# A change to a kernel

A Trainium2 kernel in Tile for eight cores. Each change is traced through the code before it is run; then its result is given, and at the end why.

## The inputs

From the reference program:

~~~python
D_MODEL = 1024
BATCH = 1
SEQ = 1024
DEPTH = 1
GRID_W = 64
CTX_LEN = 256
N_MOD = 9
D_FF = 2816
MLA_HEADS = 12
QK_NOPE = 64
QK_ROPE = 32
V_HEAD = 64
Q_RANK = 256
KV_RANK = 128
MLA_WIDTH = MLA_HEADS * V_HEAD
SSM_GROUPS = 16
SSM_CH = 16
SSM_WIDTH = SSM_GROUPS * SSM_CH
SSM_STATE = 64
D_MIX = MLA_WIDTH + SSM_WIDTH
D_IN = Q_RANK + KV_RANK + QK_ROPE + SSM_WIDTH
ROPE_BASE = 10000.0
ATTN_SCALE = (QK_NOPE + QK_ROPE) ** -0.5
Q_BLOCK = 128
EPS = 1e-6
DT_MIN = 1e-3
DT_MAX = 1e-1
kernel_name = "hymba_mla_s5_macaron_dit"
_first_inputs = setup_float32
_narrow_inputs = setup_float32
~~~

The reference program's inputs, by name, type and shape, before any split over the cores:

~~~text
x: bfloat16 [1, 1024, 1024]
c: bfloat16 [1, 1024]
ctx: bfloat16 [1, 256, 1024]
c_ctx: bfloat16 [1024]
w_mod: bfloat16 [1, 1024, 9216]
b_mod: bfloat16 [1, 9216]
g_ffn1: bfloat16 [1, 1024]
w_gu1: bfloat16 [1, 1024, 5632]
w_down1: bfloat16 [1, 2816, 1024]
g_mix: bfloat16 [1, 1024]
w_in: bfloat16 [1, 1024, 672]
g_cq: bfloat16 [1, 256]
w_uq: bfloat16 [1, 256, 1152]
g_ckv: bfloat16 [1, 128]
w_ukv: bfloat16 [1, 128, 1536]
lam_re: bfloat16 [1, 2, 16, 64]
lam_im: bfloat16 [1, 2, 16, 64]
log_dt: bfloat16 [1, 2, 16]
b_re: bfloat16 [1, 2, 16, 64, 16]
b_im: bfloat16 [1, 2, 16, 64, 16]
c_re: bfloat16 [1, 2, 16, 16, 64]
c_im: bfloat16 [1, 2, 16, 16, 64]
d_skip: bfloat16 [1, 256]
w_glu: bfloat16 [1, 256, 512]
g_mla_out: bfloat16 [1, 768]
g_ssm_out: bfloat16 [1, 256]
w_out: bfloat16 [1, 1024, 1024]
g_ffn2: bfloat16 [1, 1024]
w_gu2: bfloat16 [1, 1024, 5632]
w_down2: bfloat16 [1, 2816, 1024]
g_final: bfloat16 [1024]
~~~

## The kernel

This version passes the check below. Parts that the changes do not touch are left out, as marked.

~~~python
import math
from contextlib import ExitStack
import ml_dtypes
import numpy as np
import concourse.bass as bass
from concourse import mybir
F32 = mybir.dt.float32
BF = mybir.dt.bfloat16
F16 = mybir.dt.float16
ALU = mybir.AluOpType
ACTF = mybir.ActivationFunctionType
AX = mybir.AxisListType
# ... lines 13 to 47 left out
def kernel(tc, ins, outs):
    nc = tc.nc
    out = outs[0]
    V, S, PE, GP, SY = nc.vector, nc.scalar, nc.tensor, nc.gpsimd, nc.sync
    mm = PE.matmul
# ... lines 53 to 57 left out
    fl_d = nc.inline_tensor(fl_np, name="flag_tab")
    rm_d = nc.inline_tensor(rm_np, name="row_tab")
    id_d = nc.inline_tensor(np.eye(128, dtype=np.float16), name="ident_tab")
    pid_s = SY.partition_id()
    pid_a = S.partition_id()
# ... lines 63 to 72 left out
    P = ctx.enter_context(tc.tile_pool(name="persist", bufs=1))
# ... lines 74 to 76 left out
    PM = ctx_m.enter_context(tc.tile_pool(name="mixer", bufs=1))
    ctx_k = ExitStack()
    PK = ctx_k.enter_context(tc.tile_pool(name="mixer2", bufs=1))
    ctx_e = ExitStack()
    PR = ctx_e.enter_context(tc.tile_pool(name="early", bufs=1))
    PC = PR
    def psw(dtype=F32):
        return PS.tile([128, 2, 512], dtype, tag="w", bufs=2, name="psw")
    def pss(dtype=F32):
        return PS.tile([128, 512 if dtype == F32 else 1024], dtype, tag="s", bufs=3, name="pss")
    def pso():
        return PS.tile([128, 512], F32, tag="o", bufs=1, name="pso")
    c_sb = P.tile([128, 2, 8], BF, name="c_sb")
    bm = P.tile([128, 9], BF, name="bm")
    gains = P.tile([128, 4, 8], BF, name="gains")
    lam = PC.tile([128, 2, 2], BF, name="lam")
    ldt = PC.tile([128, 2], BF, name="ldt")
    bc = PC.tile([128, 2, 2, 16], BF, name="bc")
    cin = PC.tile([32, 2, 2, 64], BF, name="cin")
    dsk = PC.tile([16, 2], BF, name="dsk")
    small = PC.tile([128, 208], F32, name="small")
    ident16 = P.tile([128, 128], F16, name="ident16")
    flag = P.tile([128, 1], F16, name="flag")
    xr = PR.tile([128, 3, 1024], BF, name="xr")
    j_s = pid_s // 2
    f_s = pid_s % 2
    S.dma_start(out=c_sb[:, 0, :], in_=ins["c"][0, :].rearrange("(p k) -> p k", k=8))
    S.dma_start(out=c_sb[:, 1, :], in_=ins["c_ctx"][:].rearrange("(p k) -> p k", k=8))
    SY.dma_start(out=xr[:, 0:2, :], in_=ins["x"][0, bass.ds(j_s * 256, 256), :].rearrange("(t p) d -> p t d", p=128))
    SY.dma_start(out=xr[0:64, 2, :], in_=ins["ctx"][0, bass.ds(j_s * 64, 64), :])
    wm_v = ins["w_mod"][0].rearrange("(p k) n -> p k n", k=8)
    wmod = []
    def load_wmod(lo):
        t = RING.tile([128, 8, 384], BF, tag="ring", name=f"wmod{len(wmod)}")
        SY.dma_start(out=t[:], in_=wm_v[:, :, bass.ds(lo, 384)])
        wmod.append(t)
    load_wmod(pid_s * 384)
# ... lines 114 to 129 stand in the diff
    V.memset(epst[:], EPS)
    dumm = P.tile([128, 1], F32, name="dumm")
    ones = {}
    for n_ in (1024, 256, 128):
        ones[n_] = P.tile([128, 128], BF, name=f"ones{n_}")
        V.memset(ones[n_][:], 1.0 / n_)
    ss = P.tile([128, 3], F32, name="ss1")
    rs = P.tile([128, 3], F32, name="rs1")
    rt_ = P.tile([128, 3], F32, name="rt_")
# ... lines 139 to 154 stand in the diff
    V.tensor_tensor(scr2[:], xr[:, 1, :], xr[:, 1, :], ALU.mult)
    V.tensor_reduce(ss[:, 1:2], scr2[:], AX.X, ALU.add)
# ... lines 157 to 163 stand in the diff
            for k in range(8):
                mm(pm[:, 2 * i : 2 * i + 2], lhsT=tiles[i // 3][:, k, (i % 3) * 128 : (i % 3) * 128 + 128], rhs=sc[:, k, :], start=k == 0, stop=k == 7)
        mine = P.tile([128, n, 2], F32, name=f"mmine{n}")
        V.tensor_tensor(mine[:], pm[:, 0 : 2 * n].rearrange("p (i v) -> p i v", v=2), bm[:, b0 : b0 + n].unsqueeze(2).to_broadcast([128, n, 2]), ALU.add)
        got = P.tile([128, 8, n * 2], F32, name=f"mgot{n}")
        return mine, got
    mine, got = mod_part(3, wmod[0:1], 0)
    gate1[0] = mine[0:1, 0, 0:1]
    load_wg1(0)
    with tc.collective(replica_groups=G8, shared_outs=[got[:]], sems=1) as cc:
        (recv,) = cc.sems
        inc = cc.remote_dma_broadcast_einops(got[:], mine[:].rearrange("p i v -> p (i v)"), remote_sem=recv, repeat="R p x -> S p R x")
        cc.wait_inc(recv, inc, acquire=[got[:]])
    m0 = got[:].rearrange("p r x -> p (r x)").rearrange("p (m d v) -> p m d v", m=3, v=2)
    ident = P.tile([128, 128], BF, name="ident")
    dg = PR.tile([128, 3, 128], F16, name="dg")
# ... lines 180 to 190 stand in the diff
    def modpair(m, shift, scale, gi, name):
        a = P.tile([128, 8, 2], F32, name=name)
        V.tensor_scalar(a[:], m[:, scale], 1.0, None, ALU.add)
        V.tensor_tensor(a[:], a[:], gains[:, gi, :].unsqueeze(2).to_broadcast([128, 8, 2]), ALU.mult)
        return a, m[:, shift]
# ... lines 196 to 208 stand in the diff
    for i in range(2):
        load_wmod(3072 + pid_s * 768 + 384 * i)
        load_wg1(6 + 2 * i)
    SY.dma_start(out=bm[:, 3:9], in_=ins["b_mod"][0, bass.ds(pid_s * 768 + 3072, 768)].rearrange("(i p) -> p i", p=128))
    for a in range(2):
        ps_ = slice(64 * a, 64 * a + 64)
        g_ = pid_s + 8 * a
        for r, nm in enumerate(("b_re", "b_im")):
            SY.dma_start(out=bc[ps_, r, :, :], in_=ins[nm][0][:, bass.ds(g_, 1), :, :].rearrange("d g p c -> (g p) d c"))
        for r, nm in enumerate(("c_re", "c_im")):
            for d in range(2):
# ... lines 220 to 225 stand in the diff
        n = min(4, 11 - mm0)
# ... lines 227 to 234 stand in the diff
    SY.dma_start(out=gcq[:, 2:3], in_=ins["g_ckv"][0].rearrange("(k p) -> p k", p=128))
    ktab = PK.tile([32, 2, 160], F16, name="ktab")
    SY.dma_start(out=ktab[:], in_=kt_d[bass.ds(pid_s, 1)].rearrange("s p c n -> (s p) c n"))
    rmask = PK.tile([2, 160], F16, name="rmask")
    SY.dma_start(out=rmask[:], in_=rm_d[:])
    qtab = PK.tile([96, 2, 512], F16, name="qtab")
    SY.dma_start(out=qtab[:], in_=qt_d[bass.ds(f_s, 1)].rearrange("s p c n -> (s p) c n"))
    wuq = PK.tile([128, 2, 288], BF, name="wuq")
    SY.dma_start(out=wuq[:], in_=ins["w_uq"][0].rearrange("(k p) n -> p k n", p=128)[:, :, bass.ds(j_s * 288, 288)])
    wukv = PK.tile([128, 3, 128], BF, name="wukv")
    SY.dma_start(out=wukv[:].rearrange("p h n -> p (h n)"), in_=ins["w_ukv"][0][:, bass.ds(j_s * 384, 384)])
    gmix = PM.tile([128, 8], BF, name="gmixo")
    SY.dma_start(out=gmix[:, 0:6], in_=ins["g_mla_out"][0].rearrange("(k p) -> p k", p=128))
    SY.dma_start(out=gmix[:, 6:8], in_=ins["g_ssm_out"][0].rearrange("(k p) -> p k", p=128))
    SY.dma_start(out=gains[:, 2, :], in_=ins["g_ffn2"][0].rearrange("(k p) -> p k", p=128))
    SY.dma_start(out=gains[:, 3, :], in_=ins["g_final"][:].rearrange("(k p) -> p k", p=128))
# ... lines 251 to 286 left out
    bb = t2("bb", (128, 2, 2, 16))
    bt = t2("bt", (128, 2, 16))
    cc_ = t2("cc_", (128, 2, 2, 16))
    Eh = PC.tile([128, 2, 2, 8, 16], BF, name="Eh")
    Gh = PK.tile([128, 2, 2, 8, 16], BF, name="Gh")
    Wt = PC.tile([128, 2, 2, 8, 16], BF, name="Wt")
# ... lines 293 to 299 stand in the diff
        V.tensor_scalar(dst, tmp, MAGIC, MAGIC, ALU.add, ALU.subtract)
        V.tensor_tensor(dst, tmp, dst, ALU.subtract)
    def cprod(kind, X, outr, outi, negi):
        pr = pwc[:, :, 8 * kind : 8 * kind + 8].unsqueeze(3).to_broadcast([128, 2, 8, 16])
        pi = pws[:, :, 8 * kind : 8 * kind + 8].unsqueeze(3).to_broadcast([128, 2, 8, 16])
        xr_ = X[:, 0].unsqueeze(2).to_broadcast([128, 2, 8, 16])
        xi_ = X[:, 1].unsqueeze(2).to_broadcast([128, 2, 8, 16])
        u1 = PC.tile([128, 2, 8, 16], F32, tag="cp1", name="cp1")
        u2 = PC.tile([128, 2, 8, 16], F32, tag="cp2", name="cp2")
# ... lines 309 to 337 left out
    def s5_steps():
# ... lines 339 to 436 left out
        V.tensor_tensor(bb[:, 1], bc[:, 1], frb, ALU.mult)
# ... lines 438 to 440 left out
        V.tensor_tensor(bb[:, 1], bb[:, 1], bt[:], ALU.add)
        yield 0
        pt = pss(BF)
        for r in range(2):
            PE.transpose(pt[:, 32 * r : 32 * r + 32], cin[:, r].rearrange("q a p -> q (a p)"), ident[0:32, 0:32])
        V.tensor_copy(cc_[:].rearrange("p r d c -> p (r d c)"), pt[:, 0:64])
        yield 0
        yield from cprod(0, bb, Eh[:, 0], Eh[:, 1], False)
        yield from cprod(1, cc_, Gh[:, 0], Gh[:, 1], True)
        yield from cprod(2, cc_, Wt[:, 0], Wt[:, 1], True)
        for r in range(2):
            V.tensor_copy(Wp[:, r, 0, 7:15, :], Wt[:, r, 0])
# ... lines 453 to 459 stand in the diff
        for r in range(2):
# ... lines 461 to 489 stand in the diff
            if next(s5, 1):
                return
    K = [PK.tile([128, 1280], F16, name=f"K{h}") for h in range(3)]
    Q = [PK.tile([128, 512], F16, name=f"Q{h}") for h in range(3)]
    mz = [PK.tile([128, 4, 128], F16, name=f"mz{h}") for h in range(3)]
    Vt = PK.tile([128, 10, 3, 65], F16, name="Vt")
    wkr = PK.tile([128, 8, 2, 128], BF, name="wkr")
    wbT = PK.tile([128, 928], F16, name="wbT")
    bs = PK.tile([128, 160], F16, name="bs")
    for h in range(3):
        GP.memset(K[h][96:128, :], 0.0)
        GP.memset(K[h][96:97, :], 64.0)
        GP.memset(mz[h][:], 0.0)
    GP.memset(Vt[:, :, :, 64:65], 1.0)
# ... lines 504 to 511 stand in the diff
            V.tensor_scalar(idf[:], ident16[:], flag[:], None, ALU.mult)
        p_ = pss()
        if i < 4:
            t, k0 = i // 2, (i % 2) * 4
            for k in range(4):
                mm(p_[:, 128 * k : 128 * k + 128], lhsT=xr[:, t, 128 * (k0 + k) : 128 * (k0 + k) + 128], rhs=idf[:], start=True, stop=True)
            S.copy(xT[:, k0 : k0 + 4, 128 * t : 128 * t + 128], p_[:].rearrange("p (k n) -> p k n", k=4))
        else:
            for k in range(8):
                mm(p_[:, 64 * k : 64 * k + 64], lhsT=xr[0:64, 2, 128 * k : 128 * k + 128], rhs=idf[0:64, 0:64], start=True, stop=True)
            S.copy(xT[:, :, 256:320], p_[:].rearrange("p (k n) -> p k n", k=8))
    for m in range(11):
        ps = psw()
        ch, o = c1[m // 2], (m % 2) * 128
        for g in range(2):
            for k in range(8):
                mm(ps[:, g, 0:320], lhsT=ch[:, k, g, o : o + 128], rhs=hT[:, k, :], start=k == 0, stop=k == 7)
        sg = P.tile([128, 320], F32, tag="sg", bufs=2, name="sg")
        if m == 0:
# ... lines 531 to 538 stand in the diff
                (recv,) = cc.sems
                inc = cc.remote_dma_broadcast_einops(got[:], mine[:].rearrange("p i v -> p (i v)"), remote_sem=recv, repeat="R p x -> S p R x")
                cc.wait_inc(recv, inc, acquire=[got[:]])
            m1 = got[:].rearrange("p r x -> p (r x)").rearrange("p (m d v) -> p m d v", m=6, v=2)
        adv(8)
    psrc = PR.tile([128, 8, 8, 40], F16, name="psrc")
    pdst = PK.tile([128, 8, 8, 40], F16, name="pdst")
    for dt in range(8):
        ps = pss()
        for m in range(11):
            mm(ps[:, 0:320], lhsT=d1[m // 4][:, m % 4, dt * 128 : (dt + 1) * 128], rhs=act[:, m, :], start=m == 0, stop=m == 10)
# ... lines 550 to 555 stand in the diff
    wuq4 = wuq[:].rearrange("p k (h n) -> p k h n", h=3)
    wkr1 = wkr[:, :, 1, 0:32].rearrange("p k (i t) -> p k i t", t=2)
    wik = win[:, :, 384:416].rearrange("p k (i t) -> p k i t", t=2)
    GP.tensor_copy(wkr[:, :, 0, 0:32], win[:, :, 384:416])
    GP.tensor_scalar(wkr1[:, :, :, 0], wik[:, :, :, 1], -1.0, None, ALU.mult)
    GP.tensor_copy(wkr1[:, :, :, 1], wik[:, :, :, 0])
    for k in range(2):
# ... lines 563 to 565 left out
        GP.tensor_copy(wqr[:, k, 0, :].rearrange("p (h i) -> p h i", h=3), src)
        GP.tensor_scalar(dr[:, :, :, 0], srcp[:, :, :, 1], -1.0, None, ALU.mult)
        GP.tensor_copy(dr[:, :, :, 1], srcp[:, :, :, 0])
        GP.tensor_copy(wqn[:, k], wuq4[:, k, 0:2, 0:64])
    GP.tensor_copy(wkk[:], wukv[:, 0:2, 0:64])
    with tc.collective(replica_groups=G8, shared_outs=[pdst[:]], sems=1) as cc:
        (recv,) = cc.sems
        inc = cc.remote_dma_broadcast_einops(pdst[:], psrc[:], remote_sem=recv, rearrange="R p S d x -> S p R d x")
# ... lines 574 to 591 stand in the diff
    for k in range(8):
        mm(pw[0:2, 1, 0:160], lhsT=B216[:, k, :], rhs=win[:, k, 512:672], start=k == 0, stop=k == 7)
    pw2 = pss()
    for k in range(8):
        mm(pw2[0:2, 0:256], lhsT=B216[:, k, :], rhs=wkr[:, k].rearrange("p r n -> p (r n)"), start=k == 0, stop=k == 7)
    S.copy(wbT[0:2, 0:512], pw[0:2, 0, :])
    S.copy(wbT[0:2, 512:672], pw[0:2, 1, 0:160])
    S.copy(wbT[0:2, 672:928], pw2[0:2, 0:256])
# ... lines 600 to 602 left out
    PA = ctx_a.enter_context(tc.tile_pool(name="att", bufs=1))
    x1 = P.tile([128, 8, 160], F32, name="x1")
    pv = pdst[:].rearrange("p (j f) d i -> p f j d i", f=2)
    xA = PA.tile([128, 8, 160], F16, name="xA")
# ... lines 607 to 674 left out
    V.tensor_tensor(akr[:], ktr[:, 0, :], ktr[:, 1, :], ALU.add)
# ... lines 676 to 679 left out
    gk = PA.tile([128, 8, 160], F16, name="gk")
    gkr = PA.tile([32, 8, 160], F16, name="gkr")
    gq = PA.tile([128, 8, 256], F16, name="gq")
    udst = PA.tile([128, 8, 2, 20], BF, name="udst")
    with tc.collective(replica_groups=G8, shared_outs=[gk[:], gkr[:], gq[:], udst[:]], sems=4) as cc:
        s1, s2, s3, s4 = cc.sems
        i1 = cc.remote_dma_broadcast_einops(gk[:], agk[:], remote_sem=s1, repeat="R p x -> S p R x")
        i3 = cc.remote_dma_broadcast_einops(gq[:], agq[:].rearrange("p q n -> p (q n)"), remote_sem=s3, repeat="R p x -> S p R x")
        i2 = cc.remote_dma_broadcast_einops(gkr[:], akr[:], remote_sem=s2, repeat="R p x -> S p R x")
        cc.wait_inc(s1, i1, acquire=[gk[:]])
        cc.wait_inc(s3, i3, acquire=[gq[:]])
# ... lines 691 to 696 stand in the diff
    f_p = pid_p % 2
    cqm = [gqv[:, :, q, bass.ds(f_p * 64, 64)].rearrange("p r (t i) -> p t r i", t=4) for q in range(2)]
    pc = []
    for ci, (lo, hi) in enumerate(kch):
        p_ = pss()
        n = (hi - lo) * 160
        mm(p_[:, 0:n], lhsT=wkk[:].rearrange("p h n -> p (h n)"), rhs=gk[:, lo:hi, :], start=True, stop=True)
        pc.append(p_)
        c0 = lo * 160
        S.copy(K[0][0:64, c0 : c0 + n], p_[0:64, 0:n])
# ... lines 707 to 726 stand in the diff
    GP.tensor_copy(ckv[:], gk[:])
    ckvf = ckv[:].rearrange("p r n -> p (r n)")
    S.copy(Q[2][0:64, :], pq1[0:64, 1, :])
    V.tensor_tensor(Q[2][64:96, :], qr1[64:96, 0, :], qr1[64:96, 1, :], ALU.add)
    mx = PA.tile([128, 3, 4, 3], F32, name="mx")
    ao = PA.tile([128, 4, 192], F16, name="ao")
    def k2part(ci):
        lo, hi = kch[ci]
        n = (hi - lo) * 160
        p_ = pss()
        mm(p_[0:64, 0:n], lhsT=wukv[:, 2, 0:64], rhs=gk[:, lo:hi, :], start=True, stop=True)
        S.copy(K[2][0:64, lo * 160 : lo * 160 + n], p_[0:64, 0:n])
    def vpart(kt):
        p_ = pss()
        for i in range(2):
            mm(p_[:, 192 * i : 192 * i + 192], lhsT=ckvf[:, (kt + i) * 128 : (kt + i + 1) * 128], rhs=wukv[:, :, 64:128], start=True, stop=True)
        S.copy(Vt[:, kt : kt + 2, :, 0:64], p_[:, 0:384].rearrange("p (t h e) -> p t h e", t=2, h=3))
    def maxq(h, q):
        for ci, (lo, hi) in enumerate(ck):
# ... lines 746 to 759 stand in the diff
        for i in range(2):
            k = 2 * k2 + i
            mm(ps[:, i, :], lhsT=K[h][:, 128 * k : 128 * k + 128], rhs=Q[h][:], start=True, stop=True)
        pt_ = PA.tile([128, 2, 512], F16, tag="PT", bufs=8, name="PT")
        S.activation(pt_[:], ps[:], ACTF.Exp, scale=SCALE)
        PTs[h, k2] = pt_
    def pvq(h, q, po):
        for k in range(10):
            mm(po[:, 65 * q : 65 * q + 65], lhsT=PTs[h, k // 2][:, k % 2, 128 * q : 128 * q + 128], rhs=Vt[:, k, h, :], start=k == 0, stop=k == 9)
    def pvend(h, po):
        rc = PA.tile([128, 4, 1], F32, tag="rc", bufs=2, name="rc")
        pov = po[:, 0:260].rearrange("p (q e) -> p q e", q=4)
        V.reciprocal(rc[:], pov[:, :, 64:65])
        V.tensor_tensor(ao[:, :, 64 * h : 64 * h + 64], pov[:, :, 0:64], rc[:].to_broadcast([128, 4, 64]), ALU.mult)
    wout = PM.tile([128, 8, 1024], BF, name="wout")
    wglu = PM.tile([128, 2, 512], BF, name="wglu")
    V.tensor_copy(wglu[0:1, 0, 0:1], udst[0:1, 0, 0, 0:1])
    SY.dma_start(out=wglu[:], in_=ins["w_glu"][0].rearrange("(k p) n -> p k n", p=128))
    SY.dma_start(out=wout[:], in_=ins["w_out"][0].rearrange("(k p) n -> p k n", p=128))
# ... lines 779 to 799 left out
    vv = PA.tile([128, 2, 2, 160], F32, tag="vz", name="vv")
# ... lines 801 to 806 left out
    zdst = PM.tile([128, 8, 2, 16], BF, name="zdst")
    zz = None
    def scan1():
        for a in range(2):
            GP.tensor_copy(Ut[:, 0, a, 0:32].rearrange("p (j r) -> p r j", r=8), udst[:, :, a, 16:20])
            GP.tensor_copy(Ut[:, 0, a, 32:160].rearrange("p (j r k) -> p r j k", r=8, k=4), udst[:, :, a, 0:16].rearrange("p r (j k) -> p r j k", k=4))
            GP.tensor_copy(Ut[:, 1, a, 0:32], Ut[:, 0, a, 0:32][:, ::-1])
            GP.tensor_copy(Ut[:, 1, a, 32:160], Ut[:, 0, a, 32:160][:, ::-1])
    def scan2():
        for r in range(2):
            p_ = pss()
# ... lines 818 to 824 stand in the diff
        GP.tensor_tensor(wz[:, 1], cosT[:], vv[:, 1], ALU.mult)
        GP.tensor_tensor(wt[:], sinT[:], vv[:, 0], ALU.mult)
        GP.tensor_tensor(wz[:, 1], wz[:, 1], wt[:], ALU.subtract)
    sl = slice(31, 159)
    def scan3():
        zz = PA.tile([128, 2, 2, 160], F32, tag="vz", name="zz")
        for r in range(2):
            for d in range(2):
                V.tensor_tensor_scan(zz[:, r, d, :], r8[:, d : d + 1].to_broadcast([128, 160]), wz[:, r, d, :], 0.0, ALU.mult, ALU.add)
        for r in range(2):
            GP.tensor_tensor(ht[:], cosT[:, :, sl], zz[:, r, :, sl], ALU.mult)
            GP.tensor_tensor(hu[:], sinT[:, :, sl], zz[:, 1 - r, :, sl], ALU.mult)
            op = ALU.subtract if r == 0 else ALU.add
            GP.tensor_tensor(hs[:, r, 0, :], ht[:, 0], hu[:, 0], op)
            GP.tensor_tensor(hs[:, r, 1, :][:, ::-1], ht[:, 1], hu[:, 1], op)
    gy = PA.tile([128, 256], F32, name="gy")
    gt = PA.tile([128, 256], F32, name="gt")
    gh = PA.tile([128, 256], F32, name="gh")
    def scan4():
        py = psw()
        for a in range(2):
            o_ = py[:, a, 0:128]
            r_ = slice(64 * a, 64 * a + 64)
            mm(o_, lhsT=MT[:, a, :], rhs=Ut[:, 0, a, 32:160], start=True, stop=False)
            mm(o_, lhsT=DD[:, a, :], rhs=Ut[:, 0, a, 32:160], start=False, stop=False)
# ... lines 850 to 856 stand in the diff
    def scan5():
        S.activation(gh[:], gt[:], ACTF.Tanh, scale=math.sqrt(2 / math.pi))
        GP.tensor_scalar(gh[:], gh[:], 0.5, 0.5, ALU.mult, ALU.add)
        for a in range(2):
            GP.tensor_tensor(zsrc[:, :, a, :].rearrange("p s (j k) -> p j s k", k=4), gh[:, 128 * a : 128 * a + 128].rearrange("p (j s k) -> p j s k", j=4, s=8), gy[:, 128 * a : 128 * a + 128].rearrange("p (j s k) -> p j s k", j=4, s=8), ALU.mult)
        with tc.collective(replica_groups=G8, shared_outs=[zdst[:]], sems=1) as cc:
# ... lines 863 to 921 stand in the diff
    pvend(2, po)
    ar = PM.tile([64, 8, 192], F16, name="ar")
    with tc.collective(replica_groups=G8, shared_outs=[ar[:]], sems=1) as cc:
# ... lines 925 to 948 stand in the diff
    sa = PM.tile([64, 2], F32, name="sa")
    dga = PM.tile([64, 2, 64], F16, name="dga")
    ctx_a.close()
    ctx_k.close()
    ctx_t = ExitStack()
    PT2 = ctx_t.enter_context(tc.tile_pool(name="tail", bufs=1))
    RING2 = ctx_t.enter_context(tc.tile_pool(name="ring2", bufs=10))
    arv = ar[:].rearrange("p (h f) x -> p f h x", f=2)
    sj2 = PM.tile([64, 4, 192], F16, name="sj2")
    load2(6, RING2, gate=ar[0:1, 0, 0:1])
    S.activation(sj2[:], arv[:, 0], ACTF.Square, accum_out=sa[:, 0:1])
    S.activation(sj2[:], arv[:, 1], ACTF.Square, accum_out=sa[:, 1:2])
    S.activation(sa[:], sa[:], ACTF.Sqrt, bias=epst[0:64], scale=1.0 / 768)
    V.reciprocal(sa[:], sa[:])
    for f in range(2):
        V.tensor_scalar(dga[:, f, :], ident16[0:64, 0:64], sa[:, f : f + 1], None, ALU.mult)
    pt = psw()
    for t in range(6):
        for f in range(2):
            a_, b_ = (128 * t) // 192, (128 * t) % 192
            n1 = min(128, 192 - b_)
            mm(pt[0:n1, t // 4, 128 * (t % 4) + 64 * f : 128 * (t % 4) + 64 * f + 64], lhsT=arv[:, f, a_, b_ : b_ + n1], rhs=dga[:, f, :], start=True, stop=True)
            if n1 < 128:
                mm(pt[n1:128, t // 4, 128 * (t % 4) + 64 * f : 128 * (t % 4) + 64 * f + 64], lhsT=arv[:, f, a_ + 1, 0 : 128 - n1], rhs=dga[:, f, :], start=True, stop=True)
    for t in range(6):
        src = pt[:, t // 4, 128 * (t % 4) : 128 * (t % 4) + 128]
        if t % 2:
            S.mul(mix[:, t, :], src, gmixf[:, t : t + 1])
        else:
# ... lines 978 to 989 stand in the diff
    for k in range(8):
        mm(pn[:, 0:128], lhsT=ones[1024][:], rhs=sq2[:, k, :], start=k == 0, stop=k == 7)
    rs3 = PT2.tile([128, 128], F32, name="rs3")
    S.activation(rs3[:], pn[:, 0:128], ACTF.Sqrt, bias=epst[:])
# ... lines 994 to 1006 stand in the diff
        ps = psw()
        for g in range(2):
            for k in range(8):
                mm(ps[:, g, 0:128], lhsT=t[:, k, g, (m % 2) * 128 : (m % 2) * 128 + 128], rhs=h3[:, k, :], start=k == 0, stop=k == 7)
        sg = P.tile([128, 320], F32, tag="sg", bufs=2, name="sg2")
        S.activation(sg[:, 0:128], ps[:, 0, 0:128], ACTF.Silu)
# ... lines 1013 to 1015 left out
    S.activation(dumm[:], epst[:], ACTF.Sqrt)
    x3 = PT2.tile([128, 8, 128], F32, name="x3")
    pn = pso()
    for dt in range(8):
        ps = pss()
# ... lines 1021 to 1033 left out
    for h in range(2):
        pt = pss(BF)
# ... lines 1036 to 1050 left out
~~~

## The check

Each version is built for the chip and then run in the instruction-level simulator with its race detector on. The run must end, and the outputs must be finite and agree with the reference within bounds. A version can fail by a data race, a semaphore race, a deadlock, NaN or inf, wrong values, a read of memory that it has not written, or a refusal by the build. The simulator fills memory that was never written with NaN and refuses most reads of bytes that still belong to an earlier tile. Tile gives a tile its slot at its first write; tiles of one tag take their slots in the order in which the code first writes them, while other ready work may be reordered; a deadlock over slots is found when the kernel is built. The race detector takes semaphore waits and drains, with what follows from them, as order. Queue order serves between TensorE's matmuls and transposes, except in the row-tile case below; on another engine it does not order a compute instruction's write after an earlier compute instruction's read, whatever the distance. It also counts as data races, when nothing orders them, two engines on one PSUM bank and 32-partition quadrant, reads included; two matmuls from different row tiles of one tiling mode into one bank and quadrant; and two Pool instructions in which different Q7 cores both read or both write the same 16 partitions, the cores being counted from each operand's start partition. A wait on an engine's compute instruction covers its earlier compute instructions. Most reads of SBUF or PSUM bytes last written under another tensor's name are refused, padding included.

## Change 1, to the kernel above

~~~diff
--- before.py
+++ after.py
@@ -114,16 +114,17 @@
     S.dma_start(out=bm[:, 0:3], in_=ins["b_mod"][0, bass.ds(pid_a * 384, 384)].rearrange("(i p) -> p i", p=128))
     S.dma_start(out=gains[:, 0, :], in_=ins["g_ffn1"][0].rearrange("(k p) -> p k", p=128))
     S.dma_start(out=ident16[:], in_=id_d[:])
+    S.dma_start(out=flag[:], in_=fl_d[bass.ds(pid_a % 2, 1)].rearrange("s p -> p s"))
     wg1 = ins["w_gu1"][0].rearrange("(k p) (g n) -> p k g n", p=128, g=2)
     c1 = []
     gate1 = [None]
     def load_wg1(m0):
         w = min(2, 11 - m0) * 128
         t = RING.tile([128, 8, 2, 256], BF, tag="ring", name=f"wg1_{m0}")
-        if gate1[0] is not None:
-            V.tensor_copy(t[0:1, 0, 0, 0:1], gate1[0])
-            gate1[0] = None
         for g in range(2):
+            if g and gate1[0] is not None:
+                V.tensor_copy(t[0:1, 0, 1, 0:1], gate1[0])
+                gate1[0] = None
             SY.dma_start(out=t[:, :, g, 0:w], in_=wg1[:, :, g, bass.ds(f_s * 1408 + m0 * 128, w)])
         c1.append(t)
     epst = P.tile([128, 1], F32, name="epst")
@@ -139,16 +140,11 @@
     V.memset(ss[:], 1.0)
     Wp = PC.tile([128, 2, 2, 15, 16], BF, name="Wp")
     GP.memset(Wp[:], 0.0)
-    Bp = PC.tile([128, 2, 2, 240], BF, name="Bp")
-    GP.memset(Bp[:], 0.0)
+    Bp = PC.tile([128, 2, 2, 16], BF, name="Bp")
+    selw = PC.tile([16, 240], BF, name="selw")
+    GP.memset(selw[:], 0.0)
     sc = P.tile([128, 8, 2], F16, name="sc")
     S.activation(sc[:].rearrange("p k v -> p v k"), c_sb[:], ACTF.Silu)
-    for a in range(2):
-        ps_ = slice(64 * a, 64 * a + 64)
-        g_ = pid_a + 8 * a
-        for r, nm in enumerate(("lam_re", "lam_im")):
-            S.dma_start(out=lam[ps_, r, :], in_=ins[nm][0][:, bass.ds(g_, 1), :].rearrange("d g p -> p (d g)"))
-        S.dma_start(out=ldt[ps_, :], in_=ins["log_dt"][0][:, bass.ds(g_, 1)].rearrange("d g -> g d").to_broadcast([64, 2]))
     scr = PR.tile([128, 1024], BF, name="scr")
     scr2 = PR.tile([128, 1024], BF, name="scr2")
     S.activation(scr[:], xr[:, 0, :], ACTF.Square, accum_out=ss[:, 0:1])
@@ -157,7 +153,18 @@
     S.activation(scr[0:64, :], xr[0:64, 2, :], ACTF.Square, accum_out=ss[0:64, 2:3])
     V.tensor_scalar(ss[:], ss[:], 1.0 / 1024, EPS, ALU.mult, ALU.add)
     newton(rs[:], ss[:], rt_[:])
-    mgot = []
+    xT = PR.tile([128, 8, 320], BF, name="xT")
+    idf = PR.tile([128, 128], F16, name="idf")
+    V.tensor_scalar(idf[:], ident16[:], flag[:], None, ALU.mult)
+    for t in range(2):
+        p_ = psw()
+        for k in range(8):
+            mm(p_[:, k // 4, 128 * (k % 4) : 128 * (k % 4) + 128], lhsT=xr[:, t, 128 * k : 128 * k + 128], rhs=idf[:], start=True, stop=True)
+        S.copy(xT[:, :, 128 * t : 128 * t + 128], p_[:].rearrange("p b (k n) -> p (b k) n", k=4))
+    p_ = pss()
+    for k in range(8):
+        mm(p_[:, 64 * k : 64 * k + 64], lhsT=xr[0:64, 2, 128 * k : 128 * k + 128], rhs=idf[0:64, 0:64], start=True, stop=True)
+    S.copy(xT[:, :, 256:320], p_[:].rearrange("p (k n) -> p k n", k=8))
     def mod_part(n, tiles, b0):
         pm = pss()
         for i in range(n):
@@ -180,11 +187,10 @@
     for t in range(3):
         n = 128 if t < 2 else 64
         V.tensor_scalar(dg[0:n, t, :], ident16[0:n, :], rs[0:n, t : t + 1], None, ALU.mult)
-    pt0 = [pss(), pss()]
-    pt1 = [pss(), pso()]
-    for t, pts in ((0, pt0), (1, pt1)):
-        for k in range(8):
-            mm(pts[k // 4][:, (k % 4) * 128 : (k % 4) * 128 + 128], lhsT=xr[:, t, 128 * k : 128 * k + 128], rhs=dg[:, t, :], start=True, stop=True)
+    pt0 = [pss(), pss(), pss(), pso()]
+    for k in range(8):
+        for t in range(2):
+            mm(pt0[k // 2][:, 256 * (k % 2) + 128 * t : 256 * (k % 2) + 128 * t + 128], lhsT=xr[:, t, 128 * k : 128 * k + 128], rhs=dg[:, t, :], start=True, stop=True)
     pt2 = psw()
     for k in range(8):
         mm(pt2[:, 0, 64 * k : 64 * k + 64], lhsT=xr[0:64, 2, 128 * k : 128 * k + 128], rhs=dg[0:64, 2, 0:64], start=True, stop=True)
@@ -196,13 +202,23 @@
     A1, B1 = modpair(m0, 0, 1, 0, "A1")
     hT = PR.tile([128, 8, 320], F16, name="hT")
     for k in range(8):
-        V.tensor_scalar(hT[:, k, 0:128], pt0[k // 4][:, (k % 4) * 128 : (k % 4) * 128 + 128], A1[:, k, 0:1], B1[:, k, 0:1], ALU.mult, ALU.add)
-        S.activation(hT[:, k, 128:256], pt1[k // 4][:, (k % 4) * 128 : (k % 4) * 128 + 128], ACTF.Identity, scale=A1[:, k, 0:1], bias=B1[:, k, 0:1])
-        V.tensor_scalar(hT[:, k, 256:320], pt2[:, 0, 64 * k : 64 * k + 64], A1[:, k, 1:2], B1[:, k, 1:2], ALU.mult, ALU.add)
+        px = pt0[k // 2][:, 256 * (k % 2) : 256 * (k % 2) + 256]
+        pc_ = pt2[:, 0, 64 * k : 64 * k + 64]
+        if k % 2 == 0:
+            V.tensor_scalar(hT[:, k, 0:256], px, A1[:, k, 0:1], B1[:, k, 0:1], ALU.mult, ALU.add)
+            S.activation(hT[:, k, 256:320], pc_, ACTF.Identity, scale=A1[:, k, 1:2], bias=B1[:, k, 1:2])
+        else:
+            S.activation(hT[:, k, 0:256], px, ACTF.Identity, scale=A1[:, k, 0:1], bias=B1[:, k, 0:1])
+            V.tensor_scalar(hT[:, k, 256:320], pc_, A1[:, k, 1:2], B1[:, k, 1:2], ALU.mult, ALU.add)
     V.tensor_copy(ident[:], ident16[:])
     gm1 = P.tile([128, 8, 2], F32, name="gm1")
     V.tensor_scalar(gm1[:], m0[:, 2], 8.0, None, ALU.mult)
-    SY.dma_start(out=flag[:], in_=fl_d[bass.ds(f_s, 1)].rearrange("s p -> p s"))
+    for a in range(2):
+        ps_ = slice(64 * a, 64 * a + 64)
+        g_ = pid_s + 8 * a
+        for r, nm in enumerate(("lam_re", "lam_im")):
+            SY.dma_start(out=lam[ps_, r, :], in_=ins[nm][0][:, bass.ds(g_, 1), :].rearrange("d g p -> p (d g)"))
+        SY.dma_start(out=ldt[ps_, :], in_=ins["log_dt"][0][:, bass.ds(g_, 1)].rearrange("d g -> g d").to_broadcast([64, 2]))
     SY.dma_start(out=small[:], in_=small_d[:])
     load_wg1(2)
     load_wg1(4)
@@ -220,6 +236,8 @@
                 SY.dma_start(out=cin[16 * d : 16 * d + 16, r, a, :], in_=ins[nm][0, d, bass.ds(g_, 1), :, :].rearrange("g c p -> (g c) p"))
         SY.dma_start(out=dsk[:, a : a + 1], in_=ins["d_skip"][0, bass.ds(pid_s * 16 + 128 * a, 16)].unsqueeze(1))
     load_wg1(10)
+    win = PK.tile([128, 8, 672], BF, name="win")
+    SY.dma_start(out=win[:], in_=ins["w_in"][0].rearrange("(k p) n -> p k n", p=128))
     wd1v = ins["w_down1"][0]
     d1 = []
     for mm0 in range(0, 11, 4):
@@ -227,8 +245,6 @@
         t = RING.tile([128, 4, 1024], BF, tag="ring", name=f"wd1_{mm0}")
         SY.dma_start(out=t[:, 0:n, :], in_=wd1v[bass.ds(f_s * 1408 + mm0 * 128, n * 128), :].rearrange("(m p) d -> p m d", p=128))
         d1.append(t)
-    win = PK.tile([128, 8, 672], BF, name="win")
-    SY.dma_start(out=win[:], in_=ins["w_in"][0].rearrange("(k p) n -> p k n", p=128))
     SY.dma_start(out=gains[:, 1, :], in_=ins["g_mix"][0].rearrange("(k p) -> p k", p=128))
     gcq = PK.tile([128, 3], BF, name="gcq")
     SY.dma_start(out=gcq[:, 0:2], in_=ins["g_cq"][0].rearrange("(k p) -> p k", p=128))
@@ -293,7 +309,9 @@
     ET = PK.tile([128, 2, 2, 128], BF, name="ET")
     MT = PK.tile([128, 2, 128], BF, name="MT")
     sel = PC.tile([16, 128], BF, name="sel")
-    dcol = PC.tile([128, 2], F32, name="dcol")
+    dcol = PK.tile([128, 2], F32, name="dcol")
+    Ts = PC.tile([16, 2, 240], BF, name="Ts")
+    selw = PC.tile([16, 240], BF, name="selw")
     DD = PK.tile([128, 2, 128], BF, name="DD")
     def frac(dst, src, tmp, add=0.0):
         V.tensor_scalar(tmp, src, add, None, ALU.add)
@@ -453,7 +471,11 @@
             yield 0
             V.tensor_copy(Wp[:, r, 1, 0:8, :], Wt[:, r, 1])
             yield 0
-        V.tensor_copy(Bp[:, :, :, 112:128], bb[:])
+        V.tensor_copy(Bp[:], bb[:])
+        yield 0
+        V.tensor_copy(sel[:].rearrange("q (n c) -> q n c", n=8), ident[0:16, 0:16].unsqueeze(1).to_broadcast([16, 8, 16]))
+        yield 0
+        V.tensor_copy(selw[:, 112:128], ident[0:16, 0:16])
         yield 0
         yield 1
     def s5_pe():
@@ -461,29 +483,22 @@
             pt = pss(BF)
             for d in range(2):
                 PE.transpose(pt[:, d * 128 : d * 128 + 128], Eh[:, r, d].rearrange("p n c -> p (n c)"), ident[:])
-            V.tensor_copy(ET[:, r].rearrange("p d n -> p (d n)"), pt[:, 0:256])
+            S.copy(ET[:, r].rearrange("p d n -> p (d n)"), pt[:, 0:256])
+        for a in range(2):
+            r_ = slice(64 * a, 64 * a + 64)
+            pm = pss()
+            for d in range(2):
+                for r in range(2):
+                    mm(pm[0:16, 0:240], lhsT=Bp[r_, r, d, :], rhs=Wp[r_, r, d].rearrange("p b c -> p (b c)"), start=d + r == 0, stop=d + r == 2)
+            S.copy(Ts[:, a, :], pm[0:16, 0:240])
+        pmd = pss()
+        mm(pmd[:, 0:2], lhsT=sel[:], rhs=dsk[:], start=True, stop=True)
+        S.copy(dcol[:], pmd[:, 0:2])
         for a in range(2):
             pm = pss()
-            r_ = slice(64 * a, 64 * a + 64)
-            n = 0
             for tp in range(8):
-                for d in range(2):
-                    for r in range(2):
-                        mm(
-                            pm[:, 0:128],
-                            lhsT=Bp[r_, r, d, 112 - 16 * tp : 240 - 16 * tp],
-                            rhs=Wp[r_, r, d].rearrange("p b c -> p (b c)")[:, (7 - tp) * 16 : (7 - tp) * 16 + 128],
-                            start=n == 0,
-                            stop=n == 31,
-                        )
-                        n += 1
-            V.tensor_copy(MT[:, a, :], pm[:, 0:128])
-        V.tensor_copy(sel[:].rearrange("q (n c) -> q n c", n=8), ident[0:16, 0:16].unsqueeze(1).to_broadcast([16, 8, 16]))
-        pm = pss()
-        mm(pm[:, 0:2], lhsT=sel[:], rhs=dsk[:], start=True, stop=True)
-        V.tensor_copy(dcol[:], pm[:, 0:2])
-        for a in range(2):
-            V.tensor_scalar(DD[:, a, :], ident[:], dcol[:, a : a + 1], None, ALU.mult)
+                mm(pm[:, 0:128], lhsT=selw[:, 112 - 16 * tp : 240 - 16 * tp], rhs=Ts[:, a, (7 - tp) * 16 : (7 - tp) * 16 + 128], start=tp == 0, stop=tp == 7)
+            S.copy(MT[:, a, :], pm[:, 0:128])
     s5 = s5_steps()
     def adv(n):
         for _ in range(n):
@@ -504,8 +519,6 @@
     GP.memset(wkr[:], 0.0)
     GP.memset(wbT[:], 0.0)
     GP.memset(bs[:], 0.0)
-    xT = PR.tile([128, 8, 320], BF, name="xT")
-    idf = PR.tile([128, 128], F16, name="idf")
     act = PR.tile([128, 11, 320], F16, name="act1")
     def raw_transpose(i):
         if i == 0:
@@ -531,8 +544,6 @@
             s5_exps()
         S.activation(sg[:], ps[:, 0, 0:320], ACTF.Silu)
         V.scalar_tensor_tensor(act[:, m, :], sg[:], 1.0 / 16, ps[:, 1, 0:320], ALU.mult, ALU.mult)
-        if 2 <= m < 7:
-            raw_transpose(m - 2)
         if m == 5:
             mine, got = mod_part(6, wmod[1:3], 3)
             with tc.collective(replica_groups=G8, shared_outs=[got[:]], sems=1) as cc:
@@ -550,6 +561,12 @@
         V.scalar_tensor_tensor(psrc[:, :, dt, 0:32], ps[:, 0:256].rearrange("p (s i) -> p s i", i=32), gm1[:, dt, 0:1], xT[:, dt, 0:256].rearrange("p (s i) -> p s i", i=32), ALU.mult, ALU.add)
         V.scalar_tensor_tensor(psrc[:, :, dt, 32:40], ps[:, 256:320].rearrange("p (s i) -> p s i", i=8), gm1[:, dt, 1:2], xT[:, dt, 256:320].rearrange("p (s i) -> p s i", i=8), ALU.mult, ALU.add)
         adv(8)
+        if dt == 4:
+            A2, B2 = modpair(m1, 0, 1, 1, "A2")
+            B216 = PK.tile([128, 8, 2], F16, name="B216")
+            V.tensor_copy(B216[:], B2)
+            gcqf = PK.tile([128, 3], F32, name="gcqf")
+            V.tensor_copy(gcqf[:], gcq[:])
     wqr = PK.tile([128, 2, 2, 96], BF, name="wqr")
     wkk = PK.tile([128, 2, 64], BF, name="wkk")
     wqn = PK.tile([128, 2, 2, 64], BF, name="wqn")
@@ -574,18 +591,6 @@
         cc.wait_inc(recv, inc, acquire=[pdst[:]])
     S.activation(dumm[:], epst[:], ACTF.Sqrt)
     adv(1000)
-    A2, B2 = modpair(m1, 0, 1, 1, "A2")
-    A3, B3 = modpair(m1, 3, 4, 2, "A3")
-    gm3 = P.tile([128, 8, 2], F32, name="gm3")
-    V.tensor_scalar(gm3[:], m1[:, 5], 0.5, None, ALU.mult)
-    B216 = PK.tile([128, 8, 2], F16, name="B216")
-    V.tensor_copy(B216[:], B2)
-    gcqf = PK.tile([128, 3], F32, name="gcqf")
-    V.tensor_copy(gcqf[:], gcq[:])
-    gfin = P.tile([128, 8], F32, name="gfin")
-    V.tensor_copy(gfin[:], gains[:, 3, :])
-    gmixf = PM.tile([128, 8], F32, name="gmixf")
-    V.tensor_copy(gmixf[:], gmix[:])
     pw = psw()
     for k in range(8):
         mm(pw[0:2, 0, :], lhsT=B216[:, k, :], rhs=win[:, k, 0:512], start=k == 0, stop=k == 7)
@@ -691,6 +696,15 @@
         i4 = cc.remote_dma_broadcast_einops(udst[:].rearrange("p r a k -> p r (a k)"), usrc[:].rearrange("p t a k -> p t (a k)"), remote_sem=s4, rearrange="R (S c) t x -> S (t c) R x", sizes={"c": 16})
         cc.wait_inc(s2, i2, acquire=[gkr[:]])
         cc.wait_inc(s4, i4, acquire=[udst[:]])
+    A3, B3 = modpair(m1, 3, 4, 2, "A3")
+    gm3 = P.tile([128, 8, 2], F32, name="gm3")
+    V.tensor_scalar(gm3[:], m1[:, 5], 0.5, None, ALU.mult)
+    gfin = P.tile([128, 8], F32, name="gfin")
+    V.tensor_copy(gfin[:], gains[:, 3, :])
+    gmixf = PM.tile([128, 8], F32, name="gmixf")
+    V.tensor_copy(gmixf[:], gmix[:])
+    for a in range(2):
+        V.tensor_scalar(DD[:, a, :], ident[:], dcol[:, a : a + 1], None, ALU.mult)
     ck = [(0, 480), (480, 960), (960, 1280)]
     kch = [(0, 3), (3, 6), (6, 8)]
     gqv = gq[:].rearrange("p r (q n) -> p r q n", q=2)
@@ -707,20 +721,20 @@
         V.tensor_copy(K[1][0:64, c0 : c0 + n], p_[64:128, 0:n])
     pq1 = psw()
     pq2 = psw()
-    for q in range(2):
-        mm(pq1[:, 0, :], lhsT=wqn[:, q].rearrange("p h n -> p (h n)"), rhs=cqm[q], start=q == 0, stop=q == 1)
     for r in range(2):
         for q in range(2):
             mm(pq2[0:96, r, :], lhsT=wqr[:, q, r, :], rhs=cqm[q], start=q == 0, stop=q == 1)
     for q in range(2):
+        mm(pq1[:, 0, :], lhsT=wqn[:, q].rearrange("p h n -> p (h n)"), rhs=cqm[q], start=q == 0, stop=q == 1)
+    for q in range(2):
         mm(pq1[0:64, 1, :], lhsT=wuq4[:, q, 2, 0:64], rhs=cqm[q], start=q == 0, stop=q == 1)
     S.copy(Q[0][0:64, :], pq1[0:64, 0, :])
-    qr1 = PA.tile([96, 2, 512], F32, name="qr1")
+    qr1 = PA.tile([96, 2, 512], F16, name="qr1")
     V.tensor_tensor(qr1[:], pq2[0:96], qtab[:], ALU.mult)
     V.tensor_tensor(Q[0][64:96, :], qr1[0:32, 0, :], qr1[0:32, 1, :], ALU.add)
-    for h in range(2):
+    V.tensor_copy(K[0][64:96, :].rearrange("p (r n) -> p r n", r=8), gkr[:])
+    for h in range(1, 3):
         GP.tensor_copy(K[h][64:96, :].rearrange("p (r n) -> p r n", r=8), gkr[:])
-    V.tensor_copy(K[2][64:96, :].rearrange("p (r n) -> p r n", r=8), gkr[:])
     S.copy(Q[1][0:64, :], pq1[64:128, 0, :])
     V.tensor_tensor(Q[1][64:96, :], qr1[32:64, 0, :], qr1[32:64, 1, :], ALU.add)
     ckv = PA.tile([128, 8, 160], F16, name="ckv")
@@ -746,14 +760,15 @@
             p_ = pss()
             mm(p_[:, 0 : hi - lo], lhsT=Q[h][0:96, 128 * q : 128 * q + 128], rhs=K[h][0:96, lo:hi], start=True, stop=True)
             V.tensor_reduce(mx[:, h, q, ci : ci + 1], p_[:, 0 : hi - lo], AX.X, ALU.max)
-    def maxend(h):
+    def mxA(h):
         m_ = PA.tile([128, 4], F32, tag="m1", bufs=2, name="m_")
         V.tensor_reduce(m_[:], mx[:, h], AX.X, ALU.max)
         V.tensor_scalar(mz[h][:, :, 96:97], m_[:].unsqueeze(2), -1.0 / 64, None, ALU.mult)
+    def mxB(h):
         p_ = pss()
         for q in range(4):
             mm(p_[:, 128 * q : 128 * q + 128], lhsT=mz[h][:, q, :], rhs=ident16[:], start=True, stop=True)
-        V.tensor_copy(Q[h][96:128, :], p_[96:128, :])
+        S.copy(Q[h][96:128, :], p_[96:128, :])
     PTs = {}
     def sk(h, k2):
         ps = psw()
@@ -818,7 +833,7 @@
             for d in range(2):
                 for a in range(2):
                     mm(p_[64 * a : 64 * a + 64, 160 * d : 160 * d + 160], lhsT=ET[:, r, d, 64 * a : 64 * a + 64], rhs=Ut[:, d, a, :], start=True, stop=True)
-            V.tensor_copy(vv[:, r].rearrange("p d n -> p (d n)"), p_[:, 0:320])
+            S.copy(vv[:, r].rearrange("p d n -> p (d n)"), p_[:, 0:320])
         GP.tensor_tensor(wz[:, 0], cosT[:], vv[:, 0], ALU.mult)
         GP.tensor_tensor(wt[:], sinT[:], vv[:, 1], ALU.mult)
         GP.tensor_tensor(wz[:, 0], wz[:, 0], wt[:], ALU.add)
@@ -850,7 +865,7 @@
             for d in range(2):
                 for r in range(2):
                     mm(o_, lhsT=Gh[r_, r, d].rearrange("p n c -> p (n c)"), rhs=hs[r_, r, d, :], start=False, stop=d == 1 and r == 1)
-        V.tensor_copy(gy[:].rearrange("p (a n) -> p a n", a=2), py[:, :, 0:128])
+        S.copy(gy[:].rearrange("p (a n) -> p a n", a=2), py[:, :, 0:128])
         GP.tensor_tensor(gt[:], gy[:], gy[:], ALU.mult)
         GP.tensor_scalar(gt[:], gt[:], 0.044715, 1.0, ALU.mult, ALU.add)
         GP.tensor_tensor(gt[:], gt[:], gy[:], ALU.mult)
@@ -863,59 +878,84 @@
             (recv,) = cc.sems
             inc = cc.remote_dma_broadcast_einops(zdst[:].rearrange("p t a k -> p t (a k)"), zsrc[:].rearrange("p s a k -> p s (a k)"), remote_sem=recv, rearrange="R (t c) S x -> S (R c) t x", sizes={"c": 16})
             cc.wait_inc(recv, inc, acquire=[zdst[:]])
-    for q in range(4):
-        maxq(0, q)
-    maxend(0)
+    mix = PM.tile([128, 8, 128], BF, name="mix")
+    tg = PA.tile([128, 256], F32, name="tg")
+    gl = PA.tile([128, 2, 128], F32, name="gl")
+    sqg = PA.tile([128, 2, 128], BF, name="sqg")
+    rg = PA.tile([128, 128], F32, name="rg")
+    pn_g = [None]
+    def glu1():
+        pg = psw()
+        for m in range(4):
+            for a in range(2):
+                mm(pg[:, m // 2, 128 * (m % 2) : 128 * (m % 2) + 128], lhsT=wglu[:, a, 128 * m : 128 * m + 128], rhs=zdst[:, :, a, :], start=a == 0, stop=a == 1)
+        S.activation(tg[:], pg[:, 1, 0:256], ACTF.Tanh, scale=0.5)
+        V.tensor_scalar(tg[:], tg[:], 0.5, 0.5, ALU.mult, ALU.add)
+        V.tensor_tensor(gl[:].rearrange("p a n -> p (a n)"), tg[:], pg[:, 0, 0:256], ALU.mult)
+        V.tensor_tensor(sqg[:], gl[:], gl[:], ALU.mult)
+        pn_g[0] = pn = pss()
+        for a in range(2):
+            mm(pn[:, 0:128], lhsT=ones[256][:], rhs=sqg[:, a, :], start=a == 0, stop=a == 1)
+        S.activation(rg[:], pn[:, 0:128], ACTF.Copy)
+    maxq(0, 0)
+    k2part(0)
     scan1()
-    k2part(0)
-    maxq(1, 0)
+    maxq(0, 1)
     k2part(1)
-    maxq(1, 1)
+    vpart(0)
+    maxq(0, 2)
     k2part(2)
-    scan2()
-    maxq(1, 2)
-    sk(0, 0)
-    maxq(1, 3)
-    sk(0, 1)
-    maxend(1)
-    vpart(0)
-    sk(0, 2)
     vpart(2)
-    sk(0, 3)
+    maxq(0, 3)
+    mxA(0)
     vpart(4)
-    maxq(2, 0)
-    sk(0, 4)
     vpart(6)
     vpart(8)
+    scan2()
+    mxB(0)
+    maxq(1, 0)
+    sk(0, 0)
+    maxq(1, 1)
+    sk(0, 1)
+    maxq(1, 2)
+    scan3()
+    sk(0, 2)
+    maxq(1, 3)
+    mxA(1)
+    sk(0, 3)
+    sk(0, 4)
+    mxB(1)
+    maxq(2, 0)
     po = pso()
+    pvq(0, 0, po)
+    sk(1, 0)
+    scan4()
     maxq(2, 1)
-    scan3()
-    sk(1, 0)
-    pvq(0, 0, po)
+    pvq(0, 1, po)
+    sk(1, 1)
     maxq(2, 2)
-    sk(1, 1)
-    pvq(0, 1, po)
+    pvq(0, 2, po)
+    sk(1, 2)
+    scan5()
     maxq(2, 3)
-    sk(1, 2)
-    pvq(0, 2, po)
-    maxend(2)
+    mxA(2)
     pvq(0, 3, po)
     sk(1, 3)
     pvend(0, po)
-    scan4()
     sk(1, 4)
-    sk(2, 0)
-    scan5()
+    mxB(2)
     po = pso()
     pvq(1, 0, po)
+    sk(2, 0)
+    pvq(1, 1, po)
     sk(2, 1)
-    pvq(1, 1, po)
+    pvq(1, 2, po)
     sk(2, 2)
-    pvq(1, 2, po)
-    sk(2, 3)
     pvq(1, 3, po)
     pvend(1, po)
+    sk(2, 3)
     sk(2, 4)
+    glu1()
     po = pso()
     for q in range(4):
         pvq(2, q, po)
@@ -925,24 +965,8 @@
         (recv,) = cc.sems
         inc = cc.remote_dma_broadcast_einops(ar[:], ao[:], remote_sem=recv, rearrange="R (S i) q x -> S (q i) R x", sizes={"i": 16})
         cc.wait_inc(recv, inc, acquire=[ar[:]])
-    mix = PM.tile([128, 8, 128], BF, name="mix")
-    pg = psw()
-    for m in range(4):
-        for a in range(2):
-            mm(pg[:, m // 2, 128 * (m % 2) : 128 * (m % 2) + 128], lhsT=wglu[:, a, 128 * m : 128 * m + 128], rhs=zdst[:, :, a, :], start=a == 0, stop=a == 1)
-    tg = PA.tile([128, 256], F32, name="tg")
-    S.activation(tg[:], pg[:, 1, 0:256], ACTF.Tanh, scale=0.5)
     S.activation(dumm[:], epst[:], ACTF.Sqrt)
-    V.tensor_scalar(tg[:], tg[:], 0.5, 0.5, ALU.mult, ALU.add)
-    gl = PA.tile([128, 2, 128], F32, name="gl")
-    V.tensor_tensor(gl[:].rearrange("p a n -> p (a n)"), tg[:], pg[:, 0, 0:256], ALU.mult)
-    sqg = PA.tile([128, 2, 128], BF, name="sqg")
-    V.tensor_tensor(sqg[:], gl[:], gl[:], ALU.mult)
-    pn = pss()
-    for a in range(2):
-        mm(pn[:, 0:128], lhsT=ones[256][:], rhs=sqg[:, a, :], start=a == 0, stop=a == 1)
-    rg = PA.tile([128, 128], F32, name="rg")
-    S.activation(rg[:], pn[:, 0:128], ACTF.Sqrt, bias=epst[:])
+    S.activation(rg[:], rg[:], ACTF.Sqrt, bias=epst[:])
     V.reciprocal(rg[:], rg[:])
     for a in range(2):
         V.scalar_tensor_tensor(mix[:, 6 + a, :].rearrange("p (k t) -> p t k", t=8), gl[:, a, :].rearrange("p (t k) -> p t k", t=8), gmixf[:, 6 + a : 7 + a], rg[:].rearrange("p (t k) -> p t k", t=8), ALU.mult, ALU.mult)
@@ -978,12 +1002,14 @@
             V.tensor_scalar(mix[:, t, :], src, gmixf[:, t : t + 1], None, ALU.mult)
     x2 = P.tile([128, 8, 128], F32, name="x2")
     sq2 = PT2.tile([128, 8, 128], BF, name="sq2")
+    xa3 = PT2.tile([128, 8, 128], BF, name="xa3")
     for dt in range(8):
         ps = pss()
         for k in (6, 7, 0, 1, 2, 3, 4, 5):
             mm(ps[:, 0:128], lhsT=wout[:, k, 128 * dt : 128 * dt + 128], rhs=mix[:, k, :], start=k == 6, stop=k == 5)
         V.scalar_tensor_tensor(x2[:, dt, :], ps[:, 0:128], m1[:, 2, dt, 0:1], x1[:, dt, 0:128], ALU.mult, ALU.add)
         S.activation(sq2[:, dt, :], x2[:, dt, :], ACTF.Square)
+        GP.tensor_scalar(xa3[:, dt, :], x2[:, dt, :], A3[:, dt, 0:1], None, ALU.mult)
     for i in range(7, 16):
         load2(i, RING2)
     pn = pss()
@@ -994,13 +1020,11 @@
     S.activation(dumm[:], epst[:], ACTF.Silu)
     V.reciprocal(rs3[:], rs3[:])
     h3 = PT2.tile([128, 8, 128], BF, name="h3")
-    for k in range(8):
-        ht_ = PT2.tile([128, 128], F32, tag="ht_", bufs=2, name="ht_")
-        V.scalar_tensor_tensor(ht_[:], x2[:, k, :], A3[:, k, 0:1], rs3[:], ALU.mult, ALU.mult)
-        if k % 2:
-            S.activation(h3[:, k, :], ht_[:], ACTF.Identity, bias=B3[:, k, 0:1])
-        else:
-            V.tensor_scalar(h3[:, k, :], ht_[:], B3[:, k, 0:1], None, ALU.add)
+    xr3 = PT2.tile([128, 8, 128], BF, name="xr3")
+    for h in range(2):
+        V.tensor_tensor(xr3[:, 4 * h : 4 * h + 4], xa3[:, 4 * h : 4 * h + 4], rs3[:].unsqueeze(1).to_broadcast([128, 4, 128]), ALU.mult)
+        for k in range(4 * h, 4 * h + 4):
+            V.tensor_scalar(h3[:, k, :], xr3[:, k, :], B3[:, k, 0:1], None, ALU.add)
     act2 = PT2.tile([128, 22, 128], BF, name="act2")
     for m in range(22):
         t = c2[m // 2]
~~~

### Trace

1. The diff, hunk by hunk.
- `flag` is loaded on the ACT queue, and the gate copy in `load_wg1` moves to the g=1 half.
- `Bp` shrinks to [128,2,2,16]. A `selw` [16,240] tile is made and zeroed on Pool. The `lam`/`ldt` loads move to SY.
- `xT` and `idf` are built early through `psw` (tag w) and `pss` (tag s).
- `pt0` becomes four banks, three of tag s and one of tag o. The `hT` loop is split over VectorE and ScalarE.
- The `win` load moves ahead of the `wd1` loads.
- `dcol` moves to PK. `Ts` and a `selw` are made beside `sel`.
- `s5_steps` now writes `Bp`, `sel` and `selw[:, 112:128]`. `s5_pe` forms `Ts`, then `MT` through `selw`.
- `raw_transpose` is no longer called. `A2`/`B216`/`gcqf` move to dt==4; `A3`, `gm3`, `gfin`, `gmixf` and `DD` move after the four-part collective.
- `qr1` becomes F16. The `gkr` copies change engines. `maxend` splits into `mxA` and `mxB`. Several PSUM evacuations go to ScalarE.
- `glu1` is made and the attention schedule is reordered.
- `xa3` and `xr3` replace `ht_` in the tail.

2. Gate. For `load_wg1(0)`, g=0 issues its DMA into `t[:, :, 0, 0:w]`. At g=1, `V.tensor_copy(t[0:1, 0, 1, 0:1], gate1[0])` writes one element and the DMA then overwrites it, so Tile has a write-after-write edge. `mine[0:1, 0, 0:1]` is [1,1], as is the target. Closed.

3. Early `xT`. Is `flag` written before `idf`? `S.dma_start(out=flag[:], ...)` stands before it under the same name, and `ident16` is loaded just above. For t=0, k=0..7 fill columns 0..511 of banks 0 and 1. The copy view "p b (k n) -> p (b k) n" gives [128,8,128], which matches `xT[:, :, 0:128]`. The third part is 8×64 = 512 columns, one bank. Later `psrc` reads the same `xT`. The shapes and writers agree.

4. Slots of tag s. The order is `p_`, `pm` of `mod_part`, then three in `pt0`. `p_` is released by `S.copy(xT[:, :, 256:320], ...)` and `pm` by the add into `mine`, and neither waits on `pt0`. `pt2` is the third `psw`, and its slot comes free with the copy of t=0. No cycle.

5. `hT`. `pt0[k // 2]` holds two k at 0 and 256, with t at +0 and +128, so k=7 ends at 512. For k=0 VectorE reads `pt0[0]` and for k=1 ScalarE reads the same bank; `pt2` bank 0 is also shared by both. Would that collide? The Trainium skill's PSUM page says that reads by two engines of one bank and quadrant collide, but Tile orders two engines' accesses to one bank of one tensor. Ordered.

6. `selw`. The first creation is followed by its only full write:
`selw = PC.tile([16, 240], BF, name="selw")`
`GP.memset(selw[:], 0.0)`.
Later, beside `sel`, the line `selw = PC.tile([16, 240], BF, name="selw")` stands again. It is a second `tile()` call and it rebinds the Python name. Which one do the closures see? `s5_steps` and `s5_pe` are defined inside `kernel` after the second binding and run later, so `selw` means the second tile in both.

7. Who writes the second tile? `V.tensor_copy(selw[:, 112:128], ident[0:16, 0:16])` writes 16 of 240 columns. No printed line after the second creation zeroes the rest. Lines 309 to 337 and 339 to 436 are left out as parts the change does not touch, while `selw` is a name that only the change introduces.

Now the reads, `lhsT=selw[:, 112 - 16 * tp : 240 - 16 * tp]`:
- tp=0 reads columns 112..239, of which 128..239 are unwritten.
- tp=3 reads 64..191; 64..111 and 128..191 are unwritten.
- tp=7 reads 0..127; 0..111 are unwritten.

Does slot sharing rescue it? PC is `PR`, with `bufs=1`, so one tag gives the second tile the first one's bytes once the memset has released them. Those zeros were written under the earlier tile, and the check refuses this matmul's read of bytes last written under another tensor's name. With a separate slot the bytes would be the NaN fill or another tile's data. Each placement fails at the first `MT` matmul, tp=0, a=0.

8. Rest of the S5 hunk. `Bp[:]` and `bb` are both [128,2,2,16]. The `Ts` matmuls contract 64 rows at 0 or 64, with a fresh `pm` per a, so row tiles do not share a live bank. The flags run start at (0,0) and stop at (1,1). With zeros in `selw`, output row 16·tp+q would take `Ts[q]`, which equals the old padded `Bp`; the algebra is sound and only the zeros are missing. `dcol` in PK is written by `S.copy` before the moved `DD` reads it.

9. Moved values. `m1` is bound at m==5, before dt==4. `A3` and `gmixf` are made before their first printed uses. `win` is loaded before its readers.

10. Attention. PT has 8 slots. `sk(1,3)` is the ninth write and needs `PTs[0,0]`, last read in `pvq(0, 3, po)`, which precedes it. `sk(2,3)` is the fourteenth and needs `PTs[1,0]`, freed by `pvq(1, 3, po)` just before. Tag o has one slot: `pvend(0)` precedes the second `pso`, and `pvend(1)` the third. `zz` takes `vv`'s slot in `scan3`, after the Pool readers written in `scan2`. No deadlock here.

11. `glu1` and tail. `zdst` is acquired in `scan5`, ahead of `glu1`. `rg` is copied from PSUM, then gets its Sqrt in place with the same bias. `xa3` is SBUF work on Pool with a [128,1] scalar, which is legal. `xr3` multiplies by broadcast `rs3`, and `B3` is added after: the old formula.

12. Weighing. The fault that stands is the duplicated `selw`: the zeroing reached the first tile, while the `MT` matmuls read the second, 224 of whose columns are never written under its name. It is certain on every schedule, and no earlier race or deadlock was found in the printed lines. The forecast is a refused read of unwritten or stale bytes at the first `selw` matmul.

Verdict before the run: it reads memory that it has not written, or goes out of bounds (chance of passing: 4 in 100).

### Result

The version read memory that it had not written, or went out of bounds.

~~~text
concourse.bass_interp.WorkerFailure: Worker process crashed during simulation: 1 (exit code 1), 2 (exit code 1), 3 (exit code 1), 4 (exit code 1), 5 (exit code 1), 6 (exit code 1), 8 (exit code 1)
Worker 1 raised RuntimeError: Attempt to read data for sbuf tensor selw_412 (id: 101) accessed memory that's potentially conflicting with
- selw_158 (line 144, id: 29)
(The other workers' errors are in this exception's `raised`, and on stderr.)
~~~

## Trying a fix

Steps 6 and 7 found it: Worker 1's message refuses a read of `selw_412` (id 101), the second tile, over bytes of `selw_158` (id 29, line 144), the first. The repair must give reader and memset one tile; dropping the second creation does so and needs no second memset.

~~~diff
--- before.py
+++ after.py
@@ -312,5 +312,4 @@
     dcol = PK.tile([128, 2], F32, name="dcol")
     Ts = PC.tile([16, 2, 240], BF, name="Ts")
-    selw = PC.tile([16, 240], BF, name="selw")
     DD = PK.tile([128, 2, 128], BF, name="DD")
     def frac(dst, src, tmp, add=0.0):
~~~

With one `selw`, the Pool memset covers all 240 columns, the later copy fills 112 to 127, and every window of the `MT` matmuls is written under the name that is read. The early pool loses a tile, so space does not grow, and the build had already passed. The remaining risk is a fault that the crash hid: the reordered attention, `glu1`, or the bf16 roundings of `xa3` and `xr3`. None was found in the printed lines. Chance of passing: 85 in 100.

The patched version passed the check.

The run confirms that one `selw` suffices and shows no further fault; the patched version was not run on a chip. The patch cures the fault: the reads now meet the memset's zeros, no order is added, and nothing of the change is given up. A `GP.memset` of the second tile before its partial copy would be another repair. The bf16 roundings and the reordered attention were not tested apart from each other.

## Why change 1 failed

The rule that decides is the check's own: most reads of bytes last written under another tensor's name are refused. Before the change the padded `Bp` did this work; it was created once, zeroed whole by `GP.memset(Bp[:], 0.0)`, and then written in part under the same name.

On a chip the reused bytes could still hold the memset's zeros if both tiles share the whole slot and nothing wrote between. Both tiles are of one tag in a pool with `bufs=1`, so they share the slot and harm is unlikely; not run.

The trace in hindsight. The forecast was right. Steps 6 and 7 decided it: the rebinding, then the 224 columns without a writer, recounted as 240 − 16. The windows for tp=0 (112 to 239), tp=3 (64 to 191) and tp=7 (0 to 127) recount correctly.

The result settles step 7's open choice between a shared and a separate slot: the second tile meets bytes of the first. That the tp=0 matmul made the refused read stays likely, since the message names no instruction.

Step 7 leaned on left-out lines, inferring that none zeroes the second tile; the message and the pass of the patched version bear this out.

To carry over. When a change adds a tile, search for a second `tile()` call bound to the same name, and check that the memset and every later partial write and full-width read refer to the same one.
